# A change to a kernel

A Trainium2 kernel in Tile. Each change is traced through the code before it is run; then its result is given, and at the end why.

## The inputs

From the reference program:

~~~python
D_MODEL = 2048
BATCH = 1
SEQ = 256
DEPTH = 2
GRID_W = 64
N_MIXERS = 2
HEAD_DIM = 128
A_HEADS = 16
A_KV_HEADS = 4
ROPE_THETA = 10000.0
A_Q_BLOCK = 128
A_QKV_WIDTH = (A_HEADS + 2 * A_KV_HEADS) * HEAD_DIM
B_GROUPS = ((128, 1), (512, 4), (2048, 16))
B_HEADS_PER_GROUP = 8
B_Q_BLOCK = 64
B_WIDTH = len(B_GROUPS) * B_HEADS_PER_GROUP * HEAD_DIM
B_QKV_WIDTH = 3 * B_WIDTH
REL_BUCKETS = 32
REL_MAX_DISTANCE = 1024
D_FF = 5632
CONV_WIDTH = 3
EPS = 1e-6
NEG_INF = -1e30
N_A_LAYERS = (DEPTH + 1) // 2
N_B_LAYERS = DEPTH // 2
kernel_name = "hybrid_axial_gqa_dilated_convffn_encoder"
_drawn_inputs = setup_inputs
def setup_inputs(seed: int = 0) -> dict:
    key = jax.random.key(seed)
    ks = jax.random.split(key, 16)
    f32 = jnp.float32
    nrm = lambda k, shape, sc: jax.random.normal(k, shape, f32) * sc
    return {
        "x": jax.random.normal(ks[0], (BATCH, SEQ, D_MODEL), f32),
        "a_w_qkv": nrm(ks[1], (N_A_LAYERS, D_MODEL, A_QKV_WIDTH), D_MODEL ** -0.5),
        "a_w_o": nrm(ks[2], (N_A_LAYERS, A_HEADS * HEAD_DIM, D_MODEL), (A_HEADS * HEAD_DIM) ** -0.5),
        "a_q_gain": 1.0 + nrm(ks[3], (N_A_LAYERS, HEAD_DIM), 0.02),
        "a_k_gain": 1.0 + nrm(ks[4], (N_A_LAYERS, HEAD_DIM), 0.02),
        "b_w_qkv": nrm(ks[5], (N_B_LAYERS, D_MODEL, B_QKV_WIDTH), D_MODEL ** -0.5),
        "b_w_o": nrm(ks[6], (N_B_LAYERS, B_WIDTH, D_MODEL), B_WIDTH ** -0.5),
        "rel_bias": nrm(ks[7], (REL_BUCKETS, len(B_GROUPS) * B_HEADS_PER_GROUP), 0.5),
        "mix_norm": 1.0 + nrm(ks[8], (DEPTH, D_MODEL), 0.02),
        "ffn_norm": 1.0 + nrm(ks[9], (DEPTH, D_MODEL), 0.02),
        "w_up": nrm(ks[10], (DEPTH, D_MODEL, 2 * D_FF), D_MODEL ** -0.5),
        "conv_w": nrm(ks[11], (DEPTH, CONV_WIDTH, 2 * D_FF), CONV_WIDTH ** -0.5),
        "conv_b": nrm(ks[12], (DEPTH, 2 * D_FF), 0.01),
        "w_down": nrm(ks[13], (DEPTH, D_FF, D_MODEL), D_FF ** -0.5),
        "final_norm": 1.0 + nrm(ks[14], (D_MODEL,), 0.02),
    }
def setup_inputs(seed=0):
    import zlib
    import numpy as np
    out = dict(_drawn_inputs(seed))
    spreads = {}
    factors = {'a_q_gain': 8.0,
     'a_k_gain': 8.0,
     'mix_norm': 8.0,
     'conv_b': 5.507,
     'final_norm': 21.625,
     'ffn_norm': 4.929,
     'rel_bias': 3.565}
    for name, (base, spread) in spreads.items():
        noise = np.random.default_rng([zlib.crc32(name.encode()), seed]).standard_normal(out[name].shape)
        drawn = base * np.exp(spread * noise) if base else spread * noise
        out[name] = __import__('jax').numpy.asarray(drawn.astype(out[name].dtype))
    for name, factor in factors.items():
        out[name] = (out[name] * factor).astype(out[name].dtype)
    return out
~~~

## The kernel

This version passes the check below.

~~~python
from contextlib import ExitStack
import concourse.bass as bass
import concourse.tile as tile
from concourse import mybir
from concourse._compat import with_exitstack
F32 = mybir.dt.float32
F32R = mybir.dt.float32r
AF = mybir.ActivationFunctionType
ALU = mybir.AluOpType
AX = mybir.AxisListType
P = 128
D = 2048
NT = 256
NKT = D // P
EPS = 1e-6
NPAIR = 11
NROW = 32 * NPAIR
HALVES = ((0, 6), (6, 11))
SCALE = 128.0 ** -0.5
NRAW, NHL = 4, 4
AHEAD = 60
NWARM = 9
@with_exitstack
def tile_encoder(ctx: ExitStack, tc: tile.TileContext, x, xT, w_a, w_ao, q_gain, k_gain, w_b, w_bo,
                 rel_bias, gains, w_up, conv, w_down, final_norm, rope, ident_c, onehot, out):
    nc = tc.nc
    PS = bass.MemoryType.PSUM
    cpool = ctx.enter_context(tc.tile_pool(name="cpool", bufs=1))
    hpool = ctx.enter_context(tc.tile_pool(name="hpool", bufs=1))
    spool = ctx.enter_context(tc.tile_pool(name="spool", bufs=1))
    small = ctx.enter_context(tc.tile_pool(name="small", bufs=2))
    accp = ctx.enter_context(tc.tile_pool(name="accp", bufs=4, space=PS))
    psp = ctx.enter_context(tc.tile_pool(name="psp", bufs=4, space=PS))
    dpool = ctx.enter_context(tc.tile_pool(name="dpool", bufs=1, space=bass.MemoryType.DRAM))
    ident = cpool.tile([P, P], F32, name="ident")
    gain = cpool.tile([P, 4, NKT], F32, name="gain")
    nhalf = cpool.tile([P, 8], F32, name="nhalf")
    act0 = cpool.tile([P, 8], F32, name="act0")
    nc.gpsimd.memset(nhalf, -0.5)
    ones = cpool.tile([P, P], F32, name="ones")
    nc.gpsimd.memset(ones, 1.0)
    nc.scalar.dma_start(gain, gains)
    nc.scalar.activation(act0, nhalf, AF.Copy)
    nc.gpsimd.dma_start(ident, ident_c)
    h = hpool.tile([P, 2, D], F32, name="h")
    uid = [0]
    def nm(s):
        uid[0] += 1
        return f"{s}_{uid[0]}"
    def ps_tile():
        return psp.tile([P, 512], F32, tag="ps", name=nm("ps"))
    turn = [0]
    def copy(o, i):
        turn[0] ^= 1
        if turn[0]:
            nc.scalar.activation(o, i, AF.Copy)
        else:
            nc.vector.tensor_copy(o, i)
    pending, spare = [], []
    half = [False]
    def start(gen):
        if next(gen, StopIteration) is not StopIteration:
            pending.append(gen)
    def step(mid=False):
        if mid and not half[0]:
            return
        half[0] = False
        while pending:
            at = next(pending[0], StopIteration)
            if at is not StopIteration:
                half[0] = at == "half"
                return
            pending.pop(0)
        if mid:
            return
        if spare and next(spare[0], StopIteration) is StopIteration:
            spare.pop(0)
    def drain(keep=0):
        while len(pending) > keep:
            step()
    def feed_T(acc, lhs, w, n, hh, kgs, first, last):
        raws = []
        for kg in kgs:
            raw = spool.tile([P, 2, 512], F32, tag="raw", name=nm("raw"), bufs=NRAW)
            raws.append(raw.rearrange("p a c -> p (a c)").rearrange("p (k c) -> p k c", c=NT))
            src = w[n, kg].rearrange("p (k c) -> p k c", c=512)[:, :, hh * NT:(hh + 1) * NT]
            nc.sync.dma_start(raws[-1], src)
        for i, kg in enumerate(kgs):
            wh = spool.tile([P, 2, 512], F32R, tag="wh", name=nm("wh"), bufs=NHL)
            wl = spool.tile([P, 2, 512], F32R, tag="wl", name=nm("wl"), bufs=NHL)
            wh, wl = (t.rearrange("p a c -> p (a c)").rearrange("p (k c) -> p k c", c=NT) for t in (wh, wl))
            rk = raws[i]
            with tc.high_priority(offset=AHEAD):
                nc.scalar.activation(wh, rk, AF.Copy)
                nc.vector.tensor_tensor(wl, rk, wh.bitcast(F32), ALU.subtract)
            begin, end = first and i == 0, last and i == len(kgs) - 1
            order = [(kt, j) for kt in range(4) for j in range(2)]
            for n_run, low in enumerate((False, True) if kg % 2 == 0 else (True, False)):
                fin = end and n_run == 1
                for kt, j in sorted(order, key=lambda o: o[1]) if fin else order:
                    c = slice(j * P, (j + 1) * P)
                    st, sp = begin and n_run == 0 and kt == 0, fin and kt == 3
                    if low:
                        nc.tensor.matmul(acc[j][:, :NT], wl[:, kt, c], lhs[4 * kg + kt][0], start=st, stop=sp)
                    else:
                        nc.tensor.matmul(acc[j], wh[:, kt, c], lhs[4 * kg + kt][2], start=st, stop=sp)
            step()
    def half_raw():
        return spool.tile([P, 2, 512], F32, tag="raw", name=nm("raw"), bufs=NRAW)
    def half_hl():
        return [spool.tile([P, 2, 512], F32R, tag=t, name=nm(t), bufs=NHL) for t in ("wh", "wl")]
    def round_raw(hl, r, c):
        nc.scalar.activation(hl[0][:, c], r[:, c], AF.Copy)
        nc.vector.tensor_tensor(hl[1][:, c], r[:, c], hl[0][:, c].bitcast(F32), ALU.subtract)
    def mm_kt(accs, lhs, kg, hls, m, kt, first, last, skewed=False):
        (wh, wl), j = hls[kt // 2], kt % 2
        xh, xl = lhs[4 * kg + kt][:2]
        c = slice(m * P, (m + 1) * P)
        terms = [(xh, wh), (xl, wh), (xh, wl)] if skewed else [(xh, wh), (xh, wl), (xl, wh)]
        for i, (xx, ww) in enumerate(terms):
            nc.tensor.matmul(accs[m], xx[:, c], ww[:, j, :], start=first and kt == 0 and i == 0,
                             stop=last and kt == 3 and i == 2)
    def feed(accs, lhs, kg, wap, first, last, by_m=False):
        raws = [half_raw() for _ in range(2)]
        for i, raw in enumerate(raws):
            nc.sync.dma_start(raw.rearrange("p a c -> p (a c)"), wap[:, i * 1024:(i + 1) * 1024])
        hls = []
        for s in range(2):
            hls.append(half_hl())
            with tc.high_priority(offset=AHEAD):
                round_raw(hls[s], raws[s], slice(0, 2))
            if not by_m:
                for kt in (2 * s, 2 * s + 1):
                    for m in range(2):
                        mm_kt(accs, lhs, kg, hls, m, kt, first, last)
                    step(kt % 2 == 0)
        if by_m:
            for m in range(2):
                for kt in range(4):
                    mm_kt(accs, lhs, kg, hls, m, kt, first, last)
    def feed_first(accs2, lhs, waps, load, prep):
        raws, hls = ([[], []] for _ in range(2))
        for s in range(2):
            for b in range(2):
                raws[b].append(half_raw())
                hls[b].append(half_hl())
        def fetch(b, k0, k1):
            r = raws[b][k0 // 2].rearrange("p a c -> p (a c)")
            o = 512 * (k0 // 2 * 2)
            nc.sync.dma_start(r[:, 512 * k0 - o:512 * k1 - o], waps[b][:, 512 * k0:512 * k1])
        for k0, k1 in ((0, 1), (1, 2), (2, 4)):
            load(k0, k1)
            for b in range(2):
                fetch(b, k0, k1)
        for kt in range(4):
            prep(kt)
            for b in range(2):
                if kt == 2:
                    round_raw(hls[b][1], raws[b][1], slice(0, 2))
                elif kt < 2:
                    round_raw(hls[b][0], raws[b][0], slice(kt, kt + 1))
            for b in range(2):
                for m in range(2):
                    mm_kt(accs2[b], lhs, 0, hls[b], m, kt, True, False, kt < 2 and m == 0)
    def new_acc():
        return [accp.tile([P, 512], F32, tag="acc", name=nm("acc")) for _ in range(2)]
    def project(w, n, lhs, kgs, by_m=False):
        accs = new_acc()
        for i, kg in enumerate(kgs):
            end = i == len(kgs) - 1
            feed(accs, lhs, kg, w[n, kg], i == 0, end, by_m and end)
        return accs
    def project2(w, n0, n1, lhs, kgs, late, first_done, hook=None):
        a0, a1 = new_acc(), new_acc()
        both = ((a0, n0), (a1, n1))
        early = len(kgs) - late
        if hook:
            feed_first((a0, a1), lhs, [w[n, kgs[0]] for n in (n0, n1)], *hook(0, 0))
            order = [(i, b) for i in range(1, early) for b in range(2)]
        else:
            order = [(i, b) for b in range(2) for i in range(early)]
        order += [(i, b) for b in range(2) for i in range(early, len(kgs))]
        for i, b in order:
            if (i, b) == (early, 0):
                drain()
            (accs, n), kg = both[b], kgs[i]
            if hook:
                hook(i, b)
            feed(accs, lhs, kg, w[n, kg], i == 0, i == len(kgs) - 1)
            if b == 0 and i == len(kgs) - 1:
                first_done(a0)
        return a1
    def split(hi, lo, src):
        if lo is None:
            copy(hi, src)
            return
        nc.scalar.activation(hi, src, AF.Copy)
        nc.vector.tensor_tensor(lo, src, hi.bitcast(F32), ALU.subtract)
    def split_scaled(hi, lo, src, sc):
        nc.scalar.activation(hi, src, AF.Copy, scale=sc)
        if lo is None:
            return
        nc.vector.scalar_tensor_tensor(lo, src, sc, hi.bitcast(F32), ALU.mult, ALU.subtract)
    def mm3(o, lhsT, rhs, ls, rs, start, stop):
        (lh, ll), (rh, rl) = lhsT, rhs
        if ll is None:
            nc.tensor.matmul(o, lh[ls], rh[rs], start=start, stop=stop)
            return
        nc.tensor.matmul(o, lh[ls], rh[rs], start=start, stop=False)
        nc.tensor.matmul(o, lh[ls], rl[rs], start=False, stop=False)
        nc.tensor.matmul(o, ll[ls], rh[rs], start=False, stop=stop)
    def pair_tile(pool, shape, tag, bufs=1, whole=False):
        if whole:
            return pool.tile(shape, F32, tag=tag + "h", name=nm(tag), bufs=bufs), None
        return tuple(pool.tile(shape, F32R, tag=tag + c, name=nm(tag + c), bufs=bufs) for c in "hl")
    def new_hT(kt):
        t = hpool.tile([P, 2 * NT], F32R, tag=f"x{kt}", name=nm("xh"))
        return t[:, :NT], t[:, NT:], t
    def new_slot(kt):
        return (hpool.tile([P, NT], F32R, tag=f"ah{kt}", name=nm("ah")),
                hpool.tile([P, NT], F32R, tag=f"al{kt}", name=nm("al")))
    def new_slots(kts):
        return {kt: new_slot(kt) for kt in kts}
    def sumsq_cols(ss, n, junk):
        for m in range(2):
            nc.scalar.activation(junk(), h[:, m, n * 512:(n + 1) * 512], AF.Square,
                                 accum_out=ss[:, m, n:n + 1])
    def block_T(o, s, b, g):
        rows, cols = slice(32 * g, 32 * g + 32), slice(32 * b, 32 * b + 32)
        nc.vector.transpose(o[cols].rearrange("p a (m t) -> p a m t", m=2)[:, :, :, rows],
                            s[rows].rearrange("p m (a c) -> p a m c", c=P)[:, :, :, cols])
    def late_transpose(hT, n, g, pool, tag):
        def put(kt, src):
            hT[kt] = new_hT(kt)
            split_scaled(*hT[kt][:2], src, gain[:, g, kt:kt + 1])
        yield
        if n < 3:
            t = pool.tile([P, 4, NT], F32, tag=tag, name=nm("tT"))
            for b in range(4):
                yield
                for gr in range(4):
                    block_T(t, h[:, :, n * 512:(n + 1) * 512], b, gr)
            yield
            for j in range(4):
                put(4 * n + j, t[:, j, :])
            return
        yield
        for kp in range(2):
            if kp:
                yield
            t = ps_tile()
            for j in range(2):
                kt = 4 * n + 2 * kp + j
                for m in range(2):
                    nc.tensor.transpose(t[:, j * NT + m * P:j * NT + (m + 1) * P],
                                        h[:, m, kt * P:(kt + 1) * P], ident)
            for j in range(2):
                put(4 * n + 2 * kp + j, t[:, j * NT:(j + 1) * NT])
    def rsqrt_mean(dst, ss, n, eps=EPS):
        w = ss.shape[-1]
        ms = small.tile([P, w], F32, tag="ms", name=nm("ms"))
        nc.vector.tensor_scalar(ms, ss, 1.0 / n, eps, op0=ALU.mult, op1=ALU.add)
        nc.gpsimd.tensor_tensor(dst, ms, nhalf[:, :w], ALU.pow)
    warm = spool.tile([P, 2, 512], F32R, tag="wl", name="warm", bufs=NHL)
    nc.vector.memset(warm[:, 0, :].bitcast(F32), 0.0)
    wps = ps_tile()
    for _ in range(NWARM):
        nc.tensor.matmul(wps, warm[:, 0, :P], warm[:, 0, :], start=True, stop=True)
    def finish_rstd(ss):
        tot = small.tile([P, 2], F32, tag="tot", name=nm("tot"))
        nc.vector.tensor_reduce(tot, ss, axis=AX.X, op=ALU.add)
        rstd = small.tile([P, 2], F32, tag="rstd", name=nm("rstd"))
        rsqrt_mean(rstd, tot, D)
        return rstd
    def add_residual(accs, n):
        for m in range(2):
            hs = h[:, m, n * 512:(n + 1) * 512]
            nc.vector.tensor_tensor(hs, accs[m], hs, ALU.add)
    def new_ss():
        return small.tile([P, 2, 4], F32, tag="ss", name=nm("ss"))
    def junk_of(pool):
        return lambda: pool.tile([P, 512], F32, tag="junk", name=nm("junk"))
    def bcast_rstd(rbc, rstd, pool):
        dg = pool.tile([P, 2, P], F32, name=nm("dg"))
        for m in range(2):
            nc.vector.tensor_scalar(dg[:, m, :], ident, rstd[:, m:m + 1], None, op0=ALU.mult)
        yield
        t = ps_tile()
        nc.tensor.matmul(t[:, :NT], ones, dg.rearrange("p m c -> p (m c)"), start=True, stop=True)
        nc.vector.tensor_copy(rbc, t[:, :NT])
    def load_taps(l):
        cr = spool.tile([P, 3, P], F32, tag="cr", name=nm("cr"), bufs=1)
        cw = spool.tile([P, NROW], F32, tag="cw", name=nm("cw"), bufs=1)
        rows = conv[l].rearrange("b o (r c) -> (b o r) c", c=P)
        nc.gpsimd.dma_start(cr[:, 0:2, :], rows[0:2 * P].rearrange("(a p) c -> p a c", p=P))
        nc.gpsimd.dma_start(cr[:NROW - 2 * P, 2, :], rows[2 * P:NROW])
        def turn():
            yield
            t = ps_tile()
            for a in range(3):
                w = min(P, NROW - a * P)
                nc.tensor.transpose(t[:, a * P:a * P + w], cr[:w, a, :], ident[:w, :w])
            nc.vector.tensor_copy(cw, t[:, :NROW])
        return cw, turn()
    def ffn(l, hT, ss_in, cw, g_next, last, side=None):
        with tc.tile_pool(name=nm("fpool"), bufs=1) as fp:
            junk = junk_of(fp)
            rstd = finish_rstd(ss_in)
            part = small.tile([P, 2], F32, tag="part", name=nm("part"), bufs=1)
            hTn, ss = {}, new_ss()
            if last:
                fin = fp.tile([P, D], F32, name="fin")
                nc.gpsimd.dma_start(fin, final_norm.partition_broadcast(P))
            def tap(n, j, i):
                k = 16 * n + 4 * (0, 2, 1, 3)[i] + j
                return cw[:, k:k + 1]
            us = [fp.tile([P, 2, 258], F32, name=nm("u")) for _ in range(3)]
            for u in us:
                nc.gpsimd.memset(u[:, :, P:P + 1], 0.0)
            rbc = fp.tile([P, NT], F32, name=nm("rbc"))
            rb4 = rbc.rearrange("p (m t) -> p m t", m=2)[:, None].to_broadcast([P, 2, 2, P])
            start(bcast_rstd(rbc, rstd, fp))
            def halves(v):
                return v.rearrange("p (m t) -> p m t", m=2)
            def up_post(acc, n, hh, c, after=None):
                u = us.pop(0)
                us.append(u)
                k0 = 2 * hh
                yield
                v = fp.tile([P, 2, NT], F32, tag="v", name=nm("v"), bufs=2)
                for j in range(2):
                    nc.scalar.activation(v[:, j], acc[j][:, NT:], AF.Copy)
                    nc.vector.tensor_tensor(v[:, j], acc[j][:, :NT], v[:, j], ALU.add)
                o = u.rearrange("p j (m t) -> p j m t", m=2)[:, :, :, :P]
                nc.vector.tensor_tensor(o, v.rearrange("p j (m t) -> p j m t", m=2), rb4, ALU.mult)
                for j in range(2):
                    nc.scalar.activation(halves(c[:, j]), halves(u[:, j])[:, :, :P], AF.Identity,
                                         bias=tap(n, k0 + j, 3), scale=tap(n, k0 + j, 1))
                yield
                for j in range(2):
                    cj = halves(c[:, j])
                    nc.vector.scalar_tensor_tensor(cj, halves(u[:, j, :NT])[:, ::-1], tap(n, k0 + j, 0), cj,
                                                   ALU.mult, ALU.add)
                    nc.vector.scalar_tensor_tensor(cj, halves(u[:, j, 1:NT + 1])[:, ::-1], tap(n, k0 + j, 2), cj,
                                                   ALU.mult, ALU.add)
                if after is None:
                    nc.scalar.activation(c, c, AF.Silu)
                else:
                    yield from after()
            def glu(cg, cv, slots, k0):
                nc.gpsimd.tensor_tensor(cv, cg, cv, ALU.mult)
                yield
                for j in range(2):
                    split(*slots[k0 + j], cv[:, j, :])
            kgs = list(range(4))
            for hf, (p0, p1) in enumerate(HALVES):
                slots = {}
                for p in range(p0, p1):
                    slots.update(new_slots(range(4 * (p - p0), 4 * (p - p0) + 4)))
                    for hh in range(2):
                        cg = fp.tile([P, 2, NT], F32, tag="cg", name=nm("cg"), bufs=2)
                        cv = fp.tile([P, 2, NT], F32, tag="cv", name=nm("cv"), bufs=2)
                        def after(cg=cg, cv=cv, slots=slots, k0=4 * (p - p0) + 2 * hh):
                            return glu(cg, cv, slots, k0)
                        ga, va = new_acc(), new_acc()
                        parts = ([0, 1], [2], [3]) if p == 0 and hh == 0 else ([0, 1], [2, 3])
                        if len(parts) == 3:
                            for k, kk in enumerate(parts):
                                if k == 2:
                                    drain()
                                feed_T(ga, hT, w_up[l], p, hh, kk, k == 0, k == 2)
                                if k == 2:
                                    start(up_post(ga, p, hh, cg))
                                feed_T(va, hT, w_up[l], NPAIR + p, hh, kk, k == 0, k == 2)
                        else:
                            for k, kk in enumerate(parts):
                                feed_T(ga, hT, w_up[l], p, hh, kk, k == 0, k == 1)
                            start(up_post(ga, p, hh, cg))
                            for k, kk in enumerate(parts):
                                feed_T(va, hT, w_up[l], NPAIR + p, hh, kk, k == 0, k == 1)
                        start(up_post(va, NPAIR + p, hh, cv, after))
                    if p == 1 and side is not None:
                        spare.append(side())
                def done(accs, n):
                    if hf == 1 and last:
                        for m in range(2):
                            cols = slice(n * 512, (n + 1) * 512)
                            hs = h[:, m, cols]
                            nc.vector.tensor_tensor(hs, accs[m], hs, ALU.add)
                            if n < 3:
                                nc.scalar.activation(junk(), hs, AF.Square, accum_out=ss[:, m, n:n + 1])
                                nc.gpsimd.tensor_tensor(hs, hs, fin[:, cols], ALU.mult)
                            else:
                                nc.vector.scalar_tensor_tensor(junk(), hs, 1.0, hs, ALU.mult, ALU.mult,
                                                               accum_out=ss[:, m, n:n + 1])
                                finish(m)
                        if n == 2:
                            nc.vector.tensor_reduce(part, ss[:, :, :3], axis=AX.X, op=ALU.add)
                            nc.vector.tensor_scalar(part, part, 1.0 / D, EPS, op0=ALU.mult, op1=ALU.add)
                        return
                    add_residual(accs, n)
                    if hf == 1:
                        sumsq_cols(ss, n, junk)
                        start(late_transpose(hTn, n, g_next, fp, "tT"))
                def finish(m):
                    ms = small.tile([P, 1], F32, tag="ms", name=nm("ms"))
                    nc.vector.tensor_scalar(ms, ss[:, m, 3:4], 1.0 / D, part[:, m:m + 1],
                                            op0=ALU.mult, op1=ALU.add)
                    r = small.tile([P, 1], F32, tag="rstd", name=nm("rstd"))
                    nc.gpsimd.tensor_tensor(r, ms, nhalf[:, :1], ALU.pow)
                    for n in (3, 0, 1, 2):
                        hs = h[:, m, n * 512:(n + 1) * 512]
                        if n == 3:
                            nc.vector.scalar_tensor_tensor(hs, hs, r, fin[:, n * 512:(n + 1) * 512],
                                                           ALU.mult, ALU.mult)
                        elif n == 0 or m == 0:
                            nc.scalar.activation(hs, hs, AF.Copy, scale=r)
                        else:
                            nc.vector.tensor_scalar(hs, hs, r, None, op0=ALU.mult)
                        eng = nc.scalar if m == 1 and n % 2 == 0 else nc.sync
                        eng.dma_start(out.rearrange("(p m) c -> m p c", m=2)[m, :, n * 512:(n + 1) * 512], hs)
                np_ = p1 - p0
                drain(1)
                wd = w_down[l][:, p0:p1]
                done(project2(wd, 0, 1, slots, list(range(np_)), 1, lambda a: done(a, 0)), 1)
                for n in (2, 3):
                    done(project(wd, n, slots, list(range(np_)), last and hf == 1 and n == 3), n)
            assert not spare
        return hTn, ss
    def out_proj(w, slots, kgs, late, g_next, junk, pool, tag):
        hTn, ss = {}, new_ss()
        def done(accs, n):
            add_residual(accs, n)
            sumsq_cols(ss, n, junk)
            start(late_transpose(hTn, n, g_next, pool, tag))
        done(project2(w, 0, 1, slots, kgs, late, lambda a: done(a, 0)), 1)
        for n in (2, 3):
            done(project(w, n, slots, kgs), n)
        return hTn, ss
    def evac_scaled(pool, accs, rstd, bufs=2):
        o = pool.tile([P, 2, 512], F32, tag="stg", name=nm("stg"), bufs=bufs)
        for m in range(2):
            nc.scalar.activation(o[:, m, :], accs[m], AF.Copy, scale=rstd[:, m:m + 1])
        return o
    def evac_split(pool, accs, rstd, whole=False):
        hi, lo = pair_tile(pool, [P, 2, 512], "v", 1, whole)
        for m in range(2):
            split_scaled(hi[:, m, :], lo if lo is None else lo[:, m, :], accs[m], rstd[:, m:m + 1])
        return hi, lo
    def heads_T(o, s):
        for hp in range(2):
            if hp:
                yield
            t = ps_tile()
            for j in range(2):
                for m in range(2):
                    i = 2 * hp + j
                    nc.tensor.transpose(t[:, j * NT + m * P:j * NT + (m + 1) * P],
                                        s[:, m, i * P:(i + 1) * P], ident)
            hi, lo = (v[:, 2 * hp:2 * hp + 2, :].rearrange("p a c -> p (a c)") for v in o)
            split(hi, lo, t)
    def heads_T_dve(o, s, pool, tag):
        hi, lo = o
        t = hi if lo is None else pool.tile([P, 4, NT], F32, tag=tag, name=nm("tT"))
        for b in range(4):
            if b:
                yield
            for g in range(4):
                block_T(t, s, b, g)
        if lo is not None:
            split(hi, lo, t)
    def mixer_a():
        with tc.tile_pool(name="apool", bufs=1) as ap:
            junk = junk_of(ap)
            hT, ss_in = {}, new_ss()
            kgs = list(range(4))
            rp = ap.tile([P, 2, 2, P], F32, tag="pTh", name="rp", bufs=2)
            gbs = ap.tile([P, 4, P], F32, tag="pTl", name="gbs", bufs=2)
            tabs = {}
            rstd = []
            def tables():
                nc.sync.dma_start(rp, rope)
                for i, (nme, g) in enumerate((("k", k_gain), ("q", q_gain))):
                    gb = gbs[:, i, :]
                    nc.sync.dma_start(gb, g.partition_broadcast(P))
                    ct = ap.tile([P, 2, P], F32, name="ct_" + nme)
                    st = ap.tile([P, 2, P], F32, name="st_" + nme)
                    gv = gb.rearrange("p (f e c) -> p f e c", f=2, e=2)
                    for m in range(2):
                        nc.gpsimd.tensor_tensor(ct[:, m, :], rp[:, 0, m, :], gb, ALU.mult)
                        so = st[:, m, :].rearrange("p (f e c) -> p f e c", f=2, e=2)
                        si = rp[:, 1, m, :].rearrange("p (f e c) -> p f e c", f=2, e=2)
                        for e in range(2):
                            nc.gpsimd.tensor_tensor(so[:, :, e, :], si[:, :, e, :], gv[:, :, 1 - e, :], ALU.mult)
                    tabs[nme] = (ct, st)
            def load_xT(n):
                xt = ap.tile([P, 4, NT], F32, tag=("qTh", "qTl", "vh", "vl")[n], name=nm("xt"))
                def load(j0, j1):
                    nc.sync.dma_start(xt[:, j0:j1, :], xT[:, 4 * n + j0:4 * n + j1, :])
                def prep(j):
                    kt = 4 * n + j
                    hT[kt] = new_hT(kt)
                    split_scaled(*hT[kt][:2], xt[:, j, :], gain[:, 0, kt:kt + 1])
                if n > 0:
                    load(0, 4)
                    for j in range(4):
                        prep(j)
                return load, prep
            def load_x(n):
                nc.sync.dma_start(h[:, :, n * 512:(n + 1) * 512],
                                  x[:, n * 512:(n + 1) * 512].rearrange("(p m) c -> p m c", m=2))
                sumsq_cols(ss_in, n, junk)
            def hook(i, b):
                if (i, b) == (0, 0):
                    return load_xT(0)
                if (i, b) == (3, 0):
                    load_x(3)
                    rstd.append(finish_rstd(ss_in))
                elif b == 0:
                    load_xT(i)
                    if i == 2:
                        tables()
                elif i < 3:
                    load_x(i - 1)
                    if i == 2:
                        load_xT(3)
                        load_x(2)
            def qk_post(accs, which, keep, scale=1.0):
                s = evac_scaled(ap, accs, rstd[0], 1)
                ct, st = tabs[which]
                ssq = small.tile([P, 8], F32, tag="ssq", name=nm("ssq"))
                r = small.tile([P, 8], F32, tag="rqk", name=nm("rqk"), bufs=3)
                ro = ap.tile([P, 2, 512], F32, tag="ro", name=nm("ro"))
                t2 = ap.tile([P, 2, 512], F32, tag="t2", name=nm("t2"))
                sq = ap.tile([P, 2, 512], F32, tag="sq", name=nm("sq"))
                for m in range(2):
                    nc.scalar.activation(sq[:, m, :], accs[m], AF.Square, scale=rstd[0][:, m:m + 1])
                rv, sv = (t.rearrange("p m (a c) -> p m a c", a=4) for t in (ro, s))
                for m in range(2):
                    t5, s5 = (t[:, m, :].rearrange("p (a f e c) -> p a f e c", a=4, f=2, e=2) for t in (t2, s))
                    st5 = st[:, m, :].rearrange("p (f e c) -> p f e c", f=2, e=2)
                    for e in range(2):
                        nc.gpsimd.tensor_tensor(t5[:, :, :, e, :], s5[:, :, :, 1 - e, :],
                                                st5[:, None, :, e, :].to_broadcast([P, 4, 2, 32]), ALU.mult)
                yield
                nc.vector.tensor_tensor(rv, sv, ct[:, :, None, :].to_broadcast([P, 2, 4, P]), ALU.mult)
                yield
                nc.vector.tensor_tensor(ro, ro, t2, ALU.add)
                nc.vector.tensor_reduce(ssq, sq.rearrange("p m (a c) -> p (m a) c", a=4), axis=AX.X, op=ALU.add)
                rsqrt_mean(r, ssq, P * scale * scale, EPS / (scale * scale))
                keep.extend((ro, r))
            slots = new_slots(range(16))
            kT = pair_tile(ap, [P, 4, NT], "kT")
            def k_gen(accs):
                keep = []
                yield from qk_post(accs, "k", keep)
                ro, rk = keep
                yield
                for m in range(2):
                    kv = ro[:, m, :].rearrange("p (a c) -> p a c", a=4)
                    nc.vector.tensor_tensor(kv, kv, rk[:, 4 * m:4 * m + 4, None].to_broadcast([P, 4, P]),
                                            ALU.mult)
                yield
                yield from heads_T_dve(kT, ro, ap, "sq")
            va = project2(w_a, 4, 5, hT, kgs, 1, lambda a: start(k_gen(a)), hook)
            v = evac_split(ap, va, rstd[0])
            cw, turn = load_taps(0)
            start(turn)
            def attend(g, accs):
                keep = []
                yield from qk_post(accs, "q", keep, SCALE)
                ro, rq = keep
                rqv = rq.rearrange("p (m a) -> p m a", m=2)
                qT = pair_tile(ap, [P, 4, NT], "qT")
                yield
                for _ in heads_T(qT, ro):
                    pass
                prs, pTs, ots = {}, {}, {}
                for k in range(6):
                    yield
                    if k < 4:
                        i = k
                        s = ps_tile()
                        for m in range(2):
                            mm3(s[:, m * NT:(m + 1) * NT], qT, kT,
                                (slice(None), i, slice(m * P, (m + 1) * P)), (slice(None), g), True, True)
                        mx = small.tile([P, 2], F32, tag="mx", name=nm("mx"), bufs=3)
                        nc.vector.tensor_reduce(mx, s.rearrange("p (m c) -> p m c", m=2), axis=AX.X,
                                                op=ALU.max, negate=True)
                        nc.vector.tensor_tensor(mx, mx, rqv[:, :, i], ALU.mult)
                        pr = ap.tile([P, 2, NT], F32, tag="pr", name=nm("pr"), bufs=2)
                        l = small.tile([P, 2], F32, tag="l", name=nm("l"), bufs=3)
                        for m in range(2):
                            nc.scalar.activation(pr[:, m, :], s[:, m * NT:(m + 1) * NT], AF.Exp,
                                                 bias=mx[:, m:m + 1], scale=rq[:, 4 * m + i:4 * m + i + 1],
                                                 accum_out=l[:, m:m + 1])
                        nc.vector.reciprocal(l, l)
                        nc.gpsimd.tensor_tensor(pr, pr, l[:, :, None].to_broadcast([P, 2, NT]), ALU.mult)
                        prs[i] = pr
                    yield "half"
                    if 1 <= k < 5:
                        i = k - 1
                        pr = prs.pop(i)
                        t = ps_tile()
                        for m in range(2):
                            for kt in range(2):
                                nc.tensor.transpose(t[:, kt * NT + m * P:kt * NT + (m + 1) * P],
                                                    pr[:, m, kt * P:(kt + 1) * P], ident)
                        pTs[i] = pair_tile(ap, [P, 2 * NT], "pT", 2)
                        split(pTs[i][0], pTs[i][1], t)
                    if k >= 2:
                        i = k - 2
                        pT = pTs.pop(i)
                        ot = ps_tile()[:, :NT]
                        for kt in range(2):
                            mm3(ot, v, pT, (slice(None), kt, slice(g * P, (g + 1) * P)),
                                (slice(None), slice(kt * NT, (kt + 1) * NT)), kt == 0, kt == 1)
                        hi, lo = slots[4 * g + i]
                        split(hi, lo, ot)
            for g in range(4):
                start(attend(g, project(w_a, g, hT, kgs)))
            return *out_proj(w_ao, slots, kgs, 1, 1, junk, ap, "sq"), cw
    scr0 = dpool.tile([8, P, 512], F32, name="scr0")
    scr1 = dpool.tile([16, P, 256], F32, name="scr1")
    def bias_lines():
        with tc.tile_pool(name="lpool", bufs=1) as lp:
            oh = lp.tile([P, 1024], F32, name="oh")
            nc.gpsimd.dma_start(oh, onehot)
            rb = lp.tile([P, 24], F32, name="rb")
            nc.gpsimd.memset(rb, 0.0)
            nc.gpsimd.memset(rb[32:33, :], -1e30)
            nc.gpsimd.dma_start(rb[:32, :], rel_bias)
            lh = lp.tile([P, 24, 32], F32, name="lh")
            nc.vector.tensor_copy(lh, rb[:, :, None].to_broadcast([P, 24, 32]))
            for b in range(6):
                for _ in range(2):
                    yield
                c0, w = ((0, 512), (512, 256), (768, 256))[b // 2]
                t = ps_tile()
                nc.tensor.matmul(t[:, :w], lh[:, 4 * b:4 * b + 4, :].rearrange("p a r -> p (a r)"),
                                 oh[:, c0:c0 + w], start=True, stop=True)
                ln = lp.tile([P, 512], F32, tag="ln", name=nm("ln"), bufs=2)
                nc.vector.tensor_copy(ln[:, :w], t[:, :w])
                dst = scr0[4 * b:4 * b + 4] if b < 2 else scr1[4 * (b - 2):4 * (b - 2) + 4]
                for i in range(4):
                    yield
                    nc.gpsimd.dma_start(dst[:, 32 * i:32 * i + 32, :], ln[:, :w])
    def mixer_b(hT, ss_in):
        with tc.tile_pool(name="bpool", bufs=1) as bp:
            junk = junk_of(bp)
            rstd = finish_rstd(ss_in)
            slots = {}
            kgs = list(range(4))
            bt0 = bp.tile([P, 4, 2, NT], F32, name="bt0")
            btg = [bp.tile([P, 4, P], F32, name=f"btg{g}") for g in range(2)]
            def biases(hf, g):
                if g == 0:
                    for m in range(2):
                        for b in range(2):
                            rho, sig = divmod(255 + b - m, 2)
                            src = bass.AP(tensor=scr0.tensor,
                                          offset=scr0.offset + 4 * hf * P * 512 + sig * 256 + rho,
                                          ap=[[511, P], [P * 512, 4], [1, P]])
                            nc.gpsimd.dma_start(bt0[:, :, m, b * P:(b + 1) * P], src)
                    return [bt0[:, i] for i in range(4)]
                bt = btg[g - 1]
                src = bass.AP(tensor=scr1.tensor,
                              offset=scr1.offset + ((g - 1) * 8 + 4 * hf) * P * 256 + 127,
                              ap=[[255, P], [P * 256, 4], [1, P]])
                nc.gpsimd.dma_start(bt, src)
                return [bt[:, i] for i in range(4)]
            cw, turn = load_taps(1)
            allp = slice(None)
            for hf in range(2):
                nmx = small.tile([P, 3, 8], F32, tag="nmx", name=nm("nmx"))
                lsum = small.tile([P, 3, 8], F32, tag="lsum", name=nm("lsum"))
                nmv = nmx.rearrange("p g (m a) -> p g m a", m=2)
                probs = []
                e = small.tile([P, 3, 8], F32, tag="e", name=nm("e"))
                def k_gen(accs, kT):
                    ks = evac_scaled(bp, accs, rstd)
                    yield
                    yield
                    yield from heads_T_dve(kT, ks, bp, "vl")
                def s_gen(g, accs, kT, bts, nmx=nmx, lsum=lsum, nmv=nmv, probs=probs, e=e):
                    qs = evac_scaled(bp, accs, rstd)
                    qT = pair_tile(bp, [P, 4, NT], "qT", 1, g > 0)
                    yield
                    yield
                    yield from heads_T_dve(qT, qs, bp, "vl")
                    W = NT if g == 0 else P
                    for i in range(4):
                        yield
                        s = ps_tile()
                        for m in range(2):
                            ks_ = (allp, i) if g == 0 else (allp, i, slice(m * P, (m + 1) * P))
                            mm3(s[:, m * W:(m + 1) * W], qT, kT, (allp, i, slice(m * P, (m + 1) * P)), ks_,
                                True, True)
                        lg = bp.tile([P, 2, NT], F32, tag="lg", name=nm("lg"), bufs=2)
                        lgv = lg[:, :, :W]
                        b = bts[i] if g == 0 else bts[i][:, None, :].to_broadcast([P, 2, P])
                        nc.vector.scalar_tensor_tensor(lgv, s[:, :2 * W].rearrange("p (m c) -> p m c", m=2),
                                                       SCALE, b, ALU.mult, ALU.add)
                        nc.vector.tensor_reduce(nmv[:, g, :, i], lgv, axis=AX.X, op=ALU.max, negate=True)
                        sl = (2 * g + 1) * 4 + i
                        if g == 0:
                            pr = [hpool.tile([P, NT], F32, tag=f"a{c}{sl}", name=nm("pr")) for c in "hl"]
                        else:
                            pt = hpool.tile([P, NT], F32, tag=f"ah{sl}", name=nm("pr"))
                            pr = [pt[:, :P], pt[:, P:]]
                        for m in range(2):
                            c = 4 * m + i
                            nc.scalar.activation(pr[m], lg[:, m, :W], AF.Exp, bias=nmx[:, g, c:c + 1],
                                                 accum_out=lsum[:, g, c:c + 1])
                        probs.append(pr)
                    if g < 2:
                        return
                    mn = small.tile([P, 8], F32, tag="mn", name=nm("mn"))
                    nc.vector.tensor_tensor(mn, nmx[:, 0, :], nmx[:, 1, :], ALU.min)
                    nc.vector.tensor_tensor(mn, mn, nmx[:, 2, :], ALU.min)
                    nc.vector.tensor_tensor(e, mn[:, None, :].to_broadcast([P, 3, 8]), nmx, ALU.subtract)
                    nc.scalar.activation(e, e, AF.Exp)
                    nc.vector.tensor_tensor(lsum, lsum, e, ALU.mult)
                    nc.vector.tensor_tensor(mn, lsum[:, 0, :], lsum[:, 1, :], ALU.add)
                    nc.vector.tensor_tensor(mn, mn, lsum[:, 2, :], ALU.add)
                    nc.vector.reciprocal(mn, mn)
                    nc.vector.tensor_tensor(e, e, mn[:, None, :].to_broadcast([P, 3, 8]), ALU.mult)
                def v_gen(g, accs, hf=hf, probs=probs, e=e):
                    v = evac_split(bp, accs, rstd, g > 0)
                    pTs = {}
                    yield
                    for k in range(5):
                        yield
                        if k < 4:
                            i = k
                            pr = probs[4 * g + i]
                            t = ps_tile()
                            for m in range(2):
                                c = 4 * m + i
                                nc.vector.tensor_scalar(pr[m], pr[m], e[:, g, c:c + 1], None, op0=ALU.mult)
                                for kt in range(2 if g == 0 else 1):
                                    nc.tensor.transpose(t[:, kt * NT + m * P:kt * NT + (m + 1) * P],
                                                        pr[m][:, kt * P:(kt + 1) * P], ident)
                            pT = pTs[i] = pair_tile(bp, [P, 2 * NT], "pT", 2, g > 0)
                            n = 2 * NT if g == 0 else NT
                            split(pT[0][:, :n], pT[1] if pT[1] is None else pT[1][:, :n], t[:, :n])
                        if k >= 1:
                            i = k - 1
                            j = i % 2
                            pT = pTs.pop(i)
                            if j == 0:
                                o = ps_tile()
                            for kt in range(2):
                                vs = (allp, kt, slice(i * P, (i + 1) * P))
                                if g == 0:
                                    mm3(o[:, j * NT:(j + 1) * NT], v, pT, vs,
                                        (allp, slice(kt * NT, (kt + 1) * NT)), kt == 0, kt == 1)
                                else:
                                    mm3(o[:, j * NT + kt * P:j * NT + (kt + 1) * P], v, pT, vs,
                                        (allp, slice(kt * P, (kt + 1) * P)), True, True)
                            sl = (2 * g + hf) * 4 + i
                            slots[sl] = new_slot(sl)
                            hi, lo = slots[sl]
                            split(hi, lo, o[:, j * NT:(j + 1) * NT])
                for g in range(3):
                    bts = biases(hf, g)
                    ka = project(w_b, 6 * g + 2 + hf, hT, kgs)
                    kT = pair_tile(bp, [P, 4, NT], "kT", 1, g > 0)
                    start(k_gen(ka, kT))
                    start(s_gen(g, project(w_b, 6 * g + hf, hT, kgs), kT, bts))
                if hf == 0:
                    start(turn)
                for g in range(3):
                    start(v_gen(g, project(w_b, 6 * g + 4 + hf, hT, kgs)))
            return *out_proj(w_bo, slots, [0, 2, 4, 1, 3, 5], 3, 3, junk, bp, "vl"), cw
    hT, ss, cw = mixer_a()
    hT, ss = ffn(0, hT, ss, cw, 2, False, bias_lines)
    hT, ss, cw = mixer_b(hT, ss)
    ffn(1, hT, ss, cw, None, True)
def _bucket(rel):
    import numpy as np
    nb, exact = 16, 8
    n = np.abs(rel)
    nf = np.maximum(n, 1).astype(np.float32)
    big = exact + (np.log(nf / np.float32(exact)) / np.float32(np.log(1024 / exact))
                   * np.float32(nb - exact)).astype(np.int32)
    big = np.minimum(big, nb - 1)
    return np.where(rel > 0, nb, 0) + np.where(n < exact, n, big)
def _constants():
    import numpy as np
    t = np.arange(NT)
    inv = (np.float32(10000.0) ** (-np.arange(32, dtype=np.float32) / np.float32(32))).astype(np.float32)
    rope = np.zeros((P, 2, 2, P), np.float32)
    for half, pos in ((0, t // 64), (1, t % 64)):
        ang = pos.astype(np.float32)[:, None] * inv[None, :]
        c, s = np.cos(ang), np.sin(ang)
        b = 64 * half
        for tab, q1, q2 in ((0, c, c), (1, -s, s)):
            rope[:, tab, :, b:b + 64] = np.concatenate([q1, q2], axis=1).reshape(P, 2, 64)
    oh = np.zeros((P, 1024), np.float32)
    pos = np.arange(512)
    rel = pos - 255
    row = np.where(np.abs(rel) <= 64, _bucket(rel), 32)
    oh[row, (pos % 2) * 256 + pos // 2] = 1.0
    pos = np.arange(255)
    rel = 2 * (pos - 127)
    for c, dil in ((512, 4), (768, 16)):
        oh[np.where(rel % dil == 0, _bucket(rel), 32), c + pos] = 1.0
    return rope, np.eye(P, dtype=np.float32), oh
def _pack(w):
    k, n = w.shape
    return w.reshape(k // 512, 4, P, n // 512, 512).transpose(3, 0, 2, 1, 4).reshape(n // 512, k // 512, P, 2048)
def kernel(**inputs):
    import numpy as np
    import concourse.bacc as _bacc
    import concourse.tile as _tile
    from concourse.bass_utils import run_bass_kernel_spmd as _run
    a = {k: np.asarray(v) for k, v in inputs.items()}
    rope, eye, oh = _constants()
    mn, fn = a["mix_norm"], a["ffn_norm"]
    gains = np.stack([mn[0], fn[0], mn[1], fn[1]]).reshape(4, NKT, P).transpose(2, 0, 1)
    conv = np.concatenate([a["conv_w"], a["conv_b"][:, None, :]], axis=1)
    conv = conv[:, [0, 2, 1, 3]].reshape(2, 4, 2 * NPAIR, 512).transpose(0, 2, 1, 3).reshape(2, 2 * NPAIR, 1, 2048)
    ins = [
        ("x", a["x"].reshape(NT, D)),
        ("xT", a["x"].reshape(P, 2, NKT, P).transpose(3, 2, 1, 0).reshape(P, NKT, NT)),
        ("w_a", _pack(a["a_w_qkv"][0])),
        ("w_ao", _pack(a["a_w_o"][0])),
        ("q_gain", a["a_q_gain"][0]),
        ("k_gain", a["a_k_gain"][0]),
        ("w_b", _pack(a["b_w_qkv"][0])),
        ("w_bo", _pack(a["b_w_o"][0])),
        ("rel_bias", a["rel_bias"]),
        ("gains", gains),
        ("w_up", np.stack([_pack(a["w_up"][l]) for l in range(2)])),
        ("conv", conv),
        ("w_down", np.stack([_pack(a["w_down"][l]) for l in range(2)])),
        ("final_norm", a["final_norm"]),
        ("rope", rope),
        ("ident", eye),
        ("onehot", oh),
    ]
    nc = _bacc.Bacc("TRN2", target_bir_lowering=False, num_devices=1)
    arrays, args = {}, []
    for name, v in ins:
        v = np.ascontiguousarray(v)
        arrays[f"in_{name}_dram"] = v
        args.append(nc.dram_tensor(f"in_{name}_dram", v.shape, mybir.dt.from_np(v.dtype), kind="ExternalInput").ap())
    args.append(nc.dram_tensor("out_0_dram", (NT, D), F32, kind="ExternalOutput").ap())
    with _tile.TileContext(nc) as tc:
        tile_encoder(tc, *args)
    r = _run(nc, [arrays], core_ids=[0])
    return r.results[0]["out_0_dram"].reshape(1, NT, D)
~~~

## The check

Each version is built for the chip and then run in the instruction-level simulator with its race detector on. The run must end, and the outputs must be finite and agree with the reference within bounds. A version can fail by a data race, a semaphore race, a deadlock, NaN or inf, wrong values, a read of memory that it has not written, or a refusal by the build. The simulator fills memory that was never written with NaN and refuses most reads of bytes that still belong to an earlier tile. Tile gives a tile its slot at its first write; tiles of one tag take their slots in the order in which the code first writes them, while other ready work may be reordered; a deadlock over slots is found when the kernel is built.

## Change 1, to the kernel above

~~~diff
--- before.py
+++ after.py
@@ -41,7 +41,6 @@
     nc.gpsimd.memset(ones, 1.0)
     nc.scalar.dma_start(gain, gains)
     nc.scalar.activation(act0, nhalf, AF.Copy)
-    nc.gpsimd.dma_start(ident, ident_c)
     h = hpool.tile([P, 2, D], F32, name="h")
     uid = [0]
     def nm(s):
@@ -288,8 +287,9 @@
         t = ps_tile()
         nc.tensor.matmul(t[:, :NT], ones, dg.rearrange("p m c -> p (m c)"), start=True, stop=True)
         nc.vector.tensor_copy(rbc, t[:, :NT])
-    def load_taps(l):
-        cr = spool.tile([P, 3, P], F32, tag="cr", name=nm("cr"), bufs=1)
+    def load_taps(l, pool):
+        cr = pool.tile([P, 2 * NT], F32, tag="pTl", name=nm("cr"), bufs=2)[:, :3 * P]
+        cr = cr.rearrange("p (a c) -> p a c", a=3)
         cw = spool.tile([P, NROW], F32, tag="cw", name=nm("cw"), bufs=1)
         rows = conv[l].rearrange("b o (r c) -> (b o r) c", c=P)
         nc.gpsimd.dma_start(cr[:, 0:2, :], rows[0:2 * P].rearrange("(a p) c -> p a c", p=P))
@@ -522,6 +522,8 @@
                         tables()
                 elif i < 3:
                     load_x(i - 1)
+                    if i == 1:
+                        nc.sync.dma_start(ident, ident_c)
                     if i == 2:
                         load_xT(3)
                         load_x(2)
@@ -564,7 +566,7 @@
                 yield from heads_T_dve(kT, ro, ap, "sq")
             va = project2(w_a, 4, 5, hT, kgs, 1, lambda a: start(k_gen(a)), hook)
             v = evac_split(ap, va, rstd[0])
-            cw, turn = load_taps(0)
+            cw, turn = load_taps(0, ap)
             start(turn)
             def attend(g, accs):
                 keep = []
@@ -624,21 +626,26 @@
     scr1 = dpool.tile([16, P, 256], F32, name="scr1")
     def bias_lines():
         with tc.tile_pool(name="lpool", bufs=1) as lp:
-            oh = lp.tile([P, 1024], F32, name="oh")
-            nc.gpsimd.dma_start(oh, onehot)
+            oc = lp.tile([P, 1024], F32, name="oc")
+            nc.gpsimd.dma_start(oc, onehot)
+            oh = lp.tile([P, 1024], F32R, name="oh")
             rb = lp.tile([P, 24], F32, name="rb")
             nc.gpsimd.memset(rb, 0.0)
             nc.gpsimd.memset(rb[32:33, :], -1e30)
             nc.gpsimd.dma_start(rb[:32, :], rel_bias)
-            lh = lp.tile([P, 24, 32], F32, name="lh")
-            nc.vector.tensor_copy(lh, rb[:, :, None].to_broadcast([P, 24, 32]))
+            nc.gpsimd.tensor_copy(oh, oc)
+            lh, ll = (lp.tile([P, 24, 32], F32R, name=t) for t in ("lh", "ll"))
+            rbb = rb[:, :, None].to_broadcast([P, 24, 32])
+            nc.gpsimd.tensor_copy(lh, rbb)
+            nc.gpsimd.tensor_tensor(ll, rbb, lh.bitcast(F32), ALU.subtract)
             for b in range(6):
                 for _ in range(2):
                     yield
                 c0, w = ((0, 512), (512, 256), (768, 256))[b // 2]
                 t = ps_tile()
-                nc.tensor.matmul(t[:, :w], lh[:, 4 * b:4 * b + 4, :].rearrange("p a r -> p (a r)"),
-                                 oh[:, c0:c0 + w], start=True, stop=True)
+                for part in (lh, ll):
+                    nc.tensor.matmul(t[:, :w], part[:, 4 * b:4 * b + 4, :].rearrange("p a r -> p (a r)"),
+                                     oh[:, c0:c0 + w], start=part is lh, stop=part is ll)
                 ln = lp.tile([P, 512], F32, tag="ln", name=nm("ln"), bufs=2)
                 nc.vector.tensor_copy(ln[:, :w], t[:, :w])
                 dst = scr0[4 * b:4 * b + 4] if b < 2 else scr1[4 * (b - 2):4 * (b - 2) + 4]
@@ -669,7 +676,7 @@
                               ap=[[255, P], [P * 256, 4], [1, P]])
                 nc.gpsimd.dma_start(bt, src)
                 return [bt[:, i] for i in range(4)]
-            cw, turn = load_taps(1)
+            cw, turn = load_taps(1, bp)
             allp = slice(None)
             for hf in range(2):
                 nmx = small.tile([P, 3, 8], F32, tag="nmx", name=nm("nmx"))
~~~

### Trace

1. The hunks in order.
 - (a) The gpsimd DMA into `ident` leaves the prologue.
 - (b) `load_taps(l, pool)`: `cr` moves from spool tag `cr` to the passed pool, tag `pTl`, `[P, 512]` F32, bufs 2, cut to 384 columns and viewed `[P, 3, 128]`.
 - (c) `ident` is loaded on the sync queue in `hook(1, 1)`.
 - (d) The call becomes `load_taps(0, ap)`.
 - (e) `bias_lines`: `onehot` lands in new `oc`; `oh`, `lh`, `ll` are F32R and written by gpsimd; one F32 matmul becomes two F32R matmuls into the same `t`.
 - (f) The call becomes `load_taps(1, bp)`.

2. `ident`: does anything read it before the new DMA in program order? With `late=1` and four `kgs`, `early` is 3, so the hooked order is (1,0), (1,1), (2,0), (2,1), (3,0), (3,1). `hook(1, 1)` takes `elif i < 3`, calls `load_x(0)`, then issues the DMA. The warm-up matmuls read `warm` only. `feed_first` reads raws and `hT`. The first `start` inside that project2 is `k_gen`, after (3,0), and it transposes with `heads_T_dve`, which uses the Vector engine. The first reader is the taps generator or `heads_T`, both later. Tile orders these reads after the DMA, and the branch `i == 1` with `b == 1` is met exactly once. Closed.

3. Shape of `cr`. `[:, :3 * P]` takes 384 of 512 columns; `p (a c) -> p a c` with a=3 gives steps 128 and 1. The writes are `cr[:, 0:2, :]` (128 partitions) and `cr[:96, 2, :]`, since NROW is 352 and 352-256=96. The reads are `cr[:w, a, :]` with w = 128, 128, 96. Every byte read is written, and columns 384 to 511 are never read. Partitions come from dim 0 only, as the Trainium skill requires in its page on SBUF.

4. Slots of `pTl` in apool, two of 2048 bytes. First writes in code order: `gbs` in `tables()` at `hook(2, 0)`, then `cr` in `load_taps(0, ap)`, then `pTs[0]` of the first `attend`. Can the third wait on something behind it?
 - `gbs` gets one slot, `cr` the other with no wait.
 - `gbs` is last read by the gpsimd products that form `ct` and `st`, all issued before.
 - `cr` is last read by the three transposes in `turn`.
 - `start(turn)` runs it to its `yield` and appends it to `pending`; the first `attend` is appended after its own `project`. `step` always advances `pending[0]`, so `turn` ends before any `attend` trip.
 
 The second pT therefore waits on transposes that precede it in PE order, and these need only the `cr` DMAs, `ident` and a PSUM tile. No cycle.

5. The same tag in bpool. The g=0 `pair_tile(bp, [P, 2 * NT], "pT", 2, g > 0)` makes `pTl` of 2048 bytes, bufs 2; for g=1 and 2 only `pTh` is used. `cr` is first written before the `hf` loop. `turn` starts under `if hf == 0`, before the first `v_gen`. So slot one holds `cr`, `pTs[0]` takes the other, and `pTs[1]` waits for `turn`, which is ahead in the FIFO. By `hf=1`, `cr` is gone. The pool remains open until `out_proj` has drained, so the read does not outlive it. Closed by `start(turn)` preceding `start(v_gen(...))`.

6. `cw` remains in spool, one buffer. Layer 1's `cw` is first written in `turn`, after ffn 0 has issued its last tap read; the result still outlives bpool. Nothing moves here.

7. Space. bias_lines grows by `oc` 4096 and `ll` 3072. Fixed pools per partition:
 - cpool 1344.
 - hpool: `h` 16384, x 16×2048=32768, ah/al 48×1024=49152, together 98304.
 - spool: three tags of 4×4096=49152 plus `cw` 1408, together 50560.
 - small about 1280.
 
 The sum is 151488. fpool in ffn 0: junk 2048, u 3×2080=6240, rbc and dg 2048, v, cg, cv and tT 4×4096=16384, together 26720. lpool: 4096+4096+96+3072+3072+4096=18528. The total is 196736, against about 208 KiB. It fits by about 16 KB.
 
 apool: junk 2048, pTh and pTl 8192, ct/st 4096, qT and v pairs 16384, stg/ro/t2/sq 16384, kT 8192, pr 4096, together 59392. 151488+59392=210880, which fits, and the old separate `cr` of 1536 made it larger. bpool: junk 2048, bt0 8192, btg 4096, stg 8192, kT 8192, v 8192, qT 8192, lg 4096, pT 8192, again 59392. Both fit.

8. Names of `lh`, `ll` in the generator expression `name=t`: could the two share one slot of a bufs=1 pool? In the same code `us` is made in a comprehension with distinct names, bufs 1, no tag, and all three are memset while alive; names therefore separate them, and `lh` and `ll` have different names. Closed.

9. Operands on gpsimd. `tensor_copy(oh, oc)` and `tensor_copy(lh, rbb)` are SBUF to SBUF, and the subtract reads `rbb` and `lh.bitcast(F32)` and writes `ll`; no PSUM is touched. The Trainium skill states in its GPSIMD page that elementwise work there is slow, not illegal. The F32R outputs give the matmul operands rounded producers, as ScalarE and VectorE writes do for `wh` and `wl`. That a gpsimd write rounds to F32R is not printed; the dtype of the output is what is declared. `lh.bitcast` on a whole tile has the form of `hi.bitcast(F32)` on tiles from `new_slot`.

10. Does a Pool instruction read what another core wrote? `rb` is memset, memset on row 32, DMA'd on rows 0 to 31, then read partition by partition; each gpsimd lane reads its own partition. The memset/DMA overlaps and the `lh` read by the subtract are tracked by Tile. `oc` is waited for through the DMA semaphore. Closed.

11. Values. `oh` holds 0 and 1, which F32R keeps exactly. `lh` is the rounded bias, `ll` the remainder, itself rounded to F32R; the sum carries about twice the F32R mantissa. A bias of order 2 stays close to its F32 value. Row 32: `lh` near -1e30, `ll` the small finite remainder; their sum is about -1e30 and cannot overflow. 0 times -1e30 is zero, so unselected rows add nothing. Rows 33 to 127 of `rb` are zero by memset. No NaN source.

12. Accumulation. The loop runs `lh` with `start=True, stop=False`, then `ll` with `start=False, stop=True`, both into `t[:, :w]`, w 512 or 256: one bank at most. By the Trainium skill's PSUM page the first matmul clears the bits and overwrites and the second adds where the first wrote. `t` is its own psp bank and no other group opens in it. `part is lh` compares the same Python objects, so the flags are right.

13. Yields. The generator keeps two yields per b plus four per store loop, so the number of steps to finish `spare` is unchanged and `assert not spare` is unaffected. The new gpsimd work precedes the first yield and waits only on work written before it, the DMAs among it; `glu` products queued behind it are delayed, not blocked for ever.

14. Weighing. No fault was found. The riskiest new access is the reuse of `pTl` by `cr`; it closes on `start(turn)` standing before the first `attend` and the first `v_gen`. The remaining doubt is the gpsimd F32R output, where nothing printed forbids it. The forecast is that the version passes.

Verdict before the run: it passes the check (chance of passing: 88 in 100).

### Result

The version passed the check.

## Why change 1 passed

A near version deadlocked:

~~~text
DeadlockException: Deadlock detected!
Tile tT_1713_9388 (needed by I-9389, InstStreamTranspose from kernel.py::229) is waiting for a slot of tag 'vl' of pool 'bpool' (bufs=1); all of that tag's slots are held by cr_1665_9166.
Tile stg_1775_9729 (needed by I-9730, InstActivation from kernel.py::443) is waiting for a slot of tag 'stg' of pool 'bpool' (bufs=2); all of that tag's slots are held by stg_1704_9347, stg_1732_9515.
Tile acc_1808_9913 (needed by I-9923, InstMatmult from kernel.py::120) is waiting for a slot of tag 'acc' of pool 'accp' (bufs=4); all of that tag's slots are held by acc_1735_9521, acc_1736_9522, acc_1776_9732, acc_1777_9733.
[cut]
~~~

From that version to this one:

~~~diff
--- before.py
+++ after.py
@@ -288,6 +288,6 @@
         nc.tensor.matmul(t[:, :NT], ones, dg.rearrange("p m c -> p (m c)"), start=True, stop=True)
         nc.vector.tensor_copy(rbc, t[:, :NT])
-    def load_taps(l, pool, tag):
-        cr = pool.tile([P, 4, NT], F32, tag=tag, name=nm("cr")).rearrange("p a c -> p (a c)")[:, :3 * P]
+    def load_taps(l, pool):
+        cr = pool.tile([P, 2 * NT], F32, tag="pTl", name=nm("cr"), bufs=2)[:, :3 * P]
         cr = cr.rearrange("p (a c) -> p a c", a=3)
         cw = spool.tile([P, NROW], F32, tag="cw", name=nm("cw"), bufs=1)
@@ -567,5 +567,5 @@
             va = project2(w_a, 4, 5, hT, kgs, 1, lambda a: start(k_gen(a)), hook)
             v = evac_split(ap, va, rstd[0])
-            cw, turn = load_taps(0, ap, "qTl")
+            cw, turn = load_taps(0, ap)
             start(turn)
             def attend(g, accs):
@@ -677,5 +677,5 @@
                 nc.gpsimd.dma_start(bt, src)
                 return [bt[:, i] for i in range(4)]
-            cw, turn = load_taps(1, bp, "vl")
+            cw, turn = load_taps(1, bp)
             allp = slice(None)
             for hf in range(2):
~~~

The easiest place to break is the slot that `cr` holds in `bpool` until `turn` has transposed it. `turn` enters `pending` at `if hf == 0: start(turn)`, behind all three groups' `k_gen` and `s_gen`, and `step` advances only `pending[0]`. So `cr` must not hold the only slot of a tag that those generators write.

The near version used `load_taps(1, bp, "vl")`, bufs 1. At g=0 `heads_T_dve(kT, ks, bp, "vl")` writes its `tT` there, because `lo` is not None. The message says that `tT_1713_9388` waits for `vl`, held by `cr_1665_9166`. Releasing `cr` takes `turn`'s TensorE transposes, which the code writes after the score matmuls that need `kT`, and `kT` needs `tT`. Both write PSUM tiles of tag `ps`, which take their slots in the order in which the code first writes them, so that is a cycle. The `stg` and `acc` waits are likely its back-up. The message names no generator; the g=0 `k_gen` is the likely one.

The passing version takes `pTl`, `bufs=2`. Its only other writer in `bpool` is `pair_tile(bp, [P, 2 * NT], "pT", 2, g > 0)` in `v_gen`, started after `turn`. The kernel before the change was safe through `cr`'s own spool tag.

The rule comes from the message and the code: a slot's holder must be released by work that does not stand behind the tile waiting for it.

On a chip. No chip run of this version is shown, and a pass in the simulator leaves that open.

The trace in hindsight. The forecast was right. Step 5 decided it: `turn` precedes the first `v_gen`, with step 4 for `apool`.

Step 10 is false: "each gpsimd lane reads its own partition". Cores are counted from the operand's start, so `nc.gpsimd.memset(rb[32:33, :], -1e30)` writes partition 32 from core 0, while the copy to `lh`, starting at 0, reads it from core 2. The GPSIMD page wants a semaphore wait there; only Tile's tracking, which the step also cites, can supply one.

The sums in step 7 recount to 196736 and 210880. Step 8 rested on an inference about names and step 9 on a guess about F32R output from gpsimd; the pass settles both for the checker only.

To carry over. When a long-lived tile is moved onto a shared tag, list every other writer of that tag and check that the instructions releasing the tile are queued ahead of the write that needs its slot.
